# A change to a kernel

A Trainium2 kernel in raw Bass. Each change is traced through the code before it is run; then its result is given, and at the end why.

## The inputs

From the reference program:

~~~python
D_MODEL = 1024
BATCH = 1
SEQ = 512
DEPTH = 2
CHUNK = 64
N_META = 16
HEAD_DIM = 64
N_Q_HEADS = D_MODEL // HEAD_DIM
N_KV_HEADS = N_Q_HEADS // 4
GROUP = N_Q_HEADS // N_KV_HEADS
WINDOW = 128
WINDOW_CHUNKS = WINDOW // CHUNK
CONV_CH = D_MODEL
CONV_K = 31
D_FF = ((8 * D_MODEL // 3 + 127) // 128) * 128
Q_W = N_Q_HEADS * HEAD_DIM
KV_W = N_KV_HEADS * HEAD_DIM
P_IN = 2 * CONV_CH + Q_W + 2 * KV_W + 2 * D_MODEL
EPS = 1e-6
NEG = -1e30
kernel_name = "hybrid_conformer_swa_sink_meta"
_drawn_inputs = setup_inputs
def setup_inputs(seed: int = 0) -> dict:
    key = jax.random.key(seed)
    ks = jax.random.split(key, 24)
    nrm = lambda k, shape, s: jax.random.normal(k, shape, jnp.float32) * s
    gain = lambda k, shape: 1.0 + nrm(k, shape, 0.05)
    return {
        "x": nrm(ks[0], (BATCH, SEQ, D_MODEL), 1.0),
        "meta_tokens": nrm(ks[1], (N_META, D_MODEL), 1.0),
        "ffn1_norm": gain(ks[2], (DEPTH, D_MODEL)),
        "ffn1_w_in": nrm(ks[3], (DEPTH, D_MODEL, 2 * D_FF), D_MODEL ** -0.5),
        "ffn1_w_out": nrm(ks[4], (DEPTH, D_FF, D_MODEL), D_FF ** -0.5),
        "mix_norm": gain(ks[5], (DEPTH, D_MODEL)),
        "w_in": nrm(ks[6], (DEPTH, D_MODEL, P_IN), D_MODEL ** -0.5),
        "gate_bias": nrm(ks[7], (DEPTH, 2 * D_MODEL), 0.02),
        "conv_w": nrm(ks[8], (DEPTH, CONV_K, CONV_CH), CONV_K ** -0.5),
        "conv_b": nrm(ks[9], (DEPTH, CONV_CH), 0.02),
        "conv_ln_g": gain(ks[10], (DEPTH, CONV_CH)),
        "conv_ln_b": nrm(ks[11], (DEPTH, CONV_CH), 0.02),
        "conv_w_out": nrm(ks[12], (DEPTH, CONV_CH, D_MODEL), CONV_CH ** -0.5),
        "q_norm": gain(ks[13], (DEPTH, HEAD_DIM)),
        "k_norm": gain(ks[14], (DEPTH, HEAD_DIM)),
        "attn_sinks": nrm(ks[15], (DEPTH, N_Q_HEADS), 0.5),
        "attn_w_out": nrm(ks[16], (DEPTH, Q_W, D_MODEL), Q_W ** -0.5),
        "w_out": nrm(ks[17], (DEPTH, D_MODEL, D_MODEL), D_MODEL ** -0.5),
        "ffn2_norm": gain(ks[18], (DEPTH, D_MODEL)),
        "ffn2_w_in": nrm(ks[19], (DEPTH, D_MODEL, 2 * D_FF), D_MODEL ** -0.5),
        "ffn2_w_out": nrm(ks[20], (DEPTH, D_FF, D_MODEL), D_FF ** -0.5),
    }
def setup_inputs(seed=0):
    import zlib
    import numpy as np
    out = dict(_drawn_inputs(seed))
    spreads = {}
    factors = {'gate_bias': 8.0,
     'conv_b': 3.191,
     'conv_ln_b': 6.589,
     'q_norm': 8.0,
     'k_norm': 8.0,
     'attn_sinks': 8.0}
    for name, (base, spread) in spreads.items():
        noise = np.random.default_rng([zlib.crc32(name.encode()), seed]).standard_normal(out[name].shape)
        drawn = base * np.exp(spread * noise) if base else spread * noise
        out[name] = __import__('jax').numpy.asarray(drawn.astype(out[name].dtype))
    for name, factor in factors.items():
        out[name] = (out[name] * factor).astype(out[name].dtype)
    return out
~~~

## The kernel

This version passes the check below. Parts that the changes do not touch are left out, as marked.

~~~python
from contextlib import ExitStack
import concourse.bass as bass
from concourse import mybir
F32, F32R = mybir.dt.float32, mybir.dt.float32r
ACT = mybir.ActivationFunctionType
ALU = mybir.AluOpType
AX = mybir.AxisListType
P = 128
DEPTH, D, SEQ, META = 2, 1024, 512, 16
CHUNK, HD, CONV_K = 64, 64, 31
FF = 2816
NT = META + SEQ
NH = NT // 2
LAST = DEPTH - 1
KD, KF = D // P, FF // P
CHUNKS = ((0, 7), (7, 14), (14, KF))
STAGES = 2 * DEPTH
KP = KD // 2
# ... lines 19 to 31 left out
ROWS = R_CW + CONV_K
TB_GATE, TB_CONV = R_GA * DEPTH, R_CW * DEPTH
A, B, GA, GB = "a", "b", "ga", "gb"
# ... lines 35 to 53 left out
U_A, U_S12, U_S43, U_A22 = (0, 8), (2, 10), (4, 12), (6, 7)
BASE_UNITS, MORE_UNITS = 8, 6
T1, T3, T2, T4, B21, B22, B11 = range(7)
PRODUCT = {"P1": (U_A, 0, B11), "P2": (U_A, 1, B21), "P3": (U_S43, 0, B22), "P4": (U_A22, 0, T4),
# ... lines 58 to 107 left out
REGION = regions()
# ... lines 109 to 129 left out
def freed(j, part):
    s, c, i = chunk_of(j)
    product = {"A": "P2", "S12": "P6", "S43": "P7", "A22": "P4"}[part]
# ... lines 133 to 137 left out
    if after_mixer:
        m = {"A": 6, "S12": 7, "S43": 5, "A22": 4}[part]
        return USED["mix", s // 2, B_MO + m] if i or part == "A22" else 0
    if i == 0:
        return USED[product, j - 1]
    if part == "A22":
        return USED[product, j - 3]
    s, c, _ = chunk_of(j - 2)
    return USED["out", s, c, {"A": 6, "S12": 7, "S43": 5}[part]]
# ... lines 147 to 150 left out
def mix_freed(l, n):
# ... lines 152 to 155 left out
    if REGION[(2 * l + 1) * KF - 1] == 0:
# ... lines 157 to 169 left out
def build(nc, x, params, qk_gain, sinks, pairs, outs7, outs8, mixes, out):
    rows = lambda w: w.rearrange("l (k p) n -> p l k n", p=P)
    ctx = ExitStack()
    with ctx:
        def sb(name, shape, dt=F32, at=ctx):
            return at.enter_context(nc.sbuf_tensor(name, shape, dt))
        def sem(name):
            return ctx.enter_context(nc.semaphore(name))
        resid = sb("resid", [P, KD, NT])
        shared = ExitStack()
        x7h, x7l = sb("x7h", [P, KP, 7 * NH], F32R, shared), sb("x7l", [P, KP, 7 * NH], F32R, shared)
        tmp = sb("tmp", [P, 8 * NH], at=shared)
# ... lines 182 to 184 left out
        wha = sb("wha", [P, BASE_UNITS, KP, P], F32R)
        whole = ExitStack()
        wfa = sb("wfa", [P, BASE_UNITS, KP, P], at=whole)
        whole.close()
        wla = sb("wla", [P, BASE_UNITS, KP, P], F32R)
# ... lines 190 to 193 left out
        prm = sb("prm", [P, KD, DEPTH * ROWS])
        lp = sb("lp", [P, KD, ROWS])
        gnext = sb("gnext", [P, KD])
        qk = sb("qk", [HD, 4])
        gkq = sb("gkq", [HD, DEPTH])
        lgkq = sb("lgkq", [HD, 1])
        sink = sb("sink", [P, DEPTH, GROUPS, 2])
# ... lines 201 to 208 left out
        whb = sb("whb", [P, MORE_UNITS, KP, P], F32R, ffn)
        whole = ExitStack()
        wfb = sb("wfb", [P, MORE_UNITS, KP, P], at=whole)
        whole.close()
        wlb = sb("wlb", [P, MORE_UNITS, KP, P], F32R, ffn)
        raw = sb("raw", [P, 2, 4 * KP, P], at=ffn)
# ... lines 215 to 226 left out
        sb("spare", [P, (MORE_UNITS * 2 * KP * P + 8 * KP * P) - (KD * NT + U_SLOTS * (CONV_K - 1 + NT)
                         + 2 * (PAD + NT) + 2 * NT + NCH * HD + 4 * P)], at=mix)
        gates_at = ExitStack()
        ga, gb = sb("ga", [P, KD, NT], at=gates_at), sb("gb", [P, KD, NT], at=gates_at)
# ... lines 231 to 234 left out
        acc_m, sq_m = pflat[:, 0:NT], pflat[:, NT:3 * NT].rearrange("p (s n) -> p s n", s=2)
# ... lines 236 to 266 left out
        def units(bufs, u, n):
            t, u = (bufs[0], u) if u < BASE_UNITS else (bufs[1], u - BASE_UNITS)
            return t[:, u:u + n, :, :].rearrange("p u k c -> p (u k) c")
        hi_units, lo_units, f32_units = (wha, whb), (wla, wlb), (wfa, wfb)
        def of_pair(j):
            post = j // KF == STAGES - 1
            return first(post), half(post)
        def x_bank(j):
            _, c, i = chunk_of(j)
            n = CHUNKS[c][1] - CHUNKS[c][0]
            return (ptr, po[:, 2, :], po[:, 3, :])[(n - 1 - i) % 3][:, 0:of_pair(j)[1]]
        def y_bank(j):
            return pov[:, 0:of_pair(j)[1]]
        def z_bank(j):
            return po[:, 0, 0:of_pair(j)[1]]
# ... lines 282 to 287 stand in the diff
            last = s * KF + CHUNKS[c][1] - 1
            return (s * len(CHUNKS) + c) * KD + m + 1, OUT_UNITS[1 - REGION[last]][m % 3], CHUNKS[c][1] - CHUNKS[c][0]
        def out_load(s, c, m):
            return (s * len(CHUNKS) + c) * (3 if m % 3 < 2 else 2) + m // 3 + 1
        def mix_units(bufs, n):
            return units(bufs, MIX_UNITS[n % 4], 2)
        def mix_turn(l, n):
            return n % 4, (l * NBLK + n) // 4 + 1
        def x7_stage(s):
            return s
        def two(ap):
            return ap.rearrange("p (h n) -> p h n", h=2)
        def two1(ap):
            return ap.rearrange("p k (h n) -> p (k h) n", h=2)
# ... lines 302 to 307 stand in the diff
        ob_in, ob_hi, ob_lo = [sem(f"ob_in{s}") for s in range(3)], sem("ob_hi"), sem("ob_lo")
        b_done, t_step, x7_hi, x7_lo = sem("b_done"), sem("t_step"), sem("x7_hi"), sem("x7_lo")
        e1_done, e5_done, e6_done = sem("e1_done"), sem("e5_done"), sem("e6_done")
        c11_taken, c12_taken = sem("c11_taken"), sem("c12_taken")
        c22_taken, c21_taken = sem("c22_taken"), sem("c21_taken")
        gate_done, h_done = sem("gate_done"), sem("h_done")
        ffn_taken, res_done = sem("ffn_taken"), sem("res_done")
        blk_used = sem("blk_used")
        out_taken = sem("out_taken")
        x_in = [sem(f"x_in{k}") for k in range(KD)]
        par_in = sem("par_in")
        const_done, halves_done = sem("const_done"), sem("halves_done")
        gkq_done = sem("gkq_done")
        x_hi, x_sq, x_lo = sem("x_hi"), sem("x_sq"), sem("x_lo")
        acc_done = sem("acc_done")
# ... lines 323 to 353 left out
                return l * GROUPS * NPOS + g * (NPOS - 1) + pos - 1
            return (l * GROUPS + g) * NPOS + pos
        def o_from(l, b):
            return tok0(max(b * SB, lead(l)))
        def short(l, g, i):
            return l == LAST and (i < 2 or i > 2 and FILL[g][i - 3][0] in (GA, GB))
        @block.sync
        def _(sp):
            def load_x(k):
                sp.dma_start(resid[:, k, :], x[:, k, :]).then_inc(x_in[k], 16)
            def load_pair(j):
                j0, j1 = run_of(j)
# ... lines 366 to 371 stand in the diff
                sp.dma_start(raw[:, j % 2, 0:KP, :], pairs[j, :, 0:KP, :]).then_inc(raw22_in[j % 2], 16)
            def load_out(s, c, m):
                count, u, k = out_block(s, c, m)
                sp.wait_ge(blk_used, out_freed(s, c, m))
                n = count - 1 - (s * len(CHUNKS) + c) * KD
                i = s * len(CHUNKS) + c
                src = outs8[s * KD + n, :, :, :] if k == KD else outs7[(i - s) * KD + n, :, :, :]
                sp.dma_start(units(f32_units, u, 2)[:, 0:k, :], src).then_inc(ob_in[m % 3], 16)
            def stage(s):
                for c, (ta, tb) in enumerate(CHUNKS):
                    for t in range(ta, tb):
                        j = s * KF + t
                        if j + 2 < run_of(j)[1]:
                            load_pair(j + 2)
                        if t == tb - 2:
                            load_out(s, c, 0)
                        if t == tb - 1:
                            load_out(s, c, 1)
# ... lines 390 to 397 stand in the diff
                stage(2 * l)
                for g in range(GROUPS):
                    sp.wait_ge(kn_ready, l * GROUPS + g + 1)
                    sp.dma_start(kn[HD:P, PAD:], kn[0:HD, PAD:]).then_inc(kn_dup, 16)
                sp.wait_ge(blk_used, USED["mix", l, B_CONV])
                load_pair((2 * l + 1) * KF)
                load_pair((2 * l + 1) * KF + 1)
                stage(2 * l + 1)
            for m in range(KD):
                sp.wait_ge(res_done, (STAGES * len(CHUNKS) - 1) * KD + m + 1)
                sp.dma_start(out[:, m, :], resid[:, m, META:]).then_inc(fin_out, 16)
            sp.wait_ge(fin_out, 16 * KD)
        @block.gpsimd
        def _(pool):
            nc.gpsimd.memset(eps64[:, :], HD * EPS).then_inc(const_done, 1)
            nc.gpsimd.memset(ident[:, :], 0.0).then_inc(const_done, 1)
            nc.gpsimd.memset(ones[:, :], 1.0).then_inc(const_done, 1)
            nc.gpsimd.memset(eps1[:, :], EPS).then_inc(const_done, 1)
            pool.wait_ge(const_done, 4)
# ... lines 417 to 427 stand in the diff
                pool.wait_ge(blk_used, mix_freed(l, n))
                pool.dma_start(mix_units(hi_units, n), mixes[l * NBLK + n, :, :, :]).then_inc(w_hi[n % 4], 16)
            def mix_lo(l, n):
                pool.wait_ge(w_neg, l * NBLK + n + 1)
                pool.dma_start(mix_units(lo_units, n), mixes[l * NBLK + n, :, :, :], accum_op=ALU.add)\
                    .then_inc(w_lo[n % 4], 16)
            def stage(s):
                for c, (ta, tb) in enumerate(CHUNKS):
                    j0, j1 = s * KF + ta, s * KF + tb
                    more = j1 < run_of(j0)[1]
                    for j in range(j0, j1):
                        if j + 2 < j1:
                            base_lo(j + 2)
                        if j + 1 < j1:
                            base22_lo(j + 1)
                    if more:
# ... lines 444 to 452 stand in the diff
                mix_lo(l, 0)
                mix_hi(l, 1)
                for n in range(2, NBLK):
                    mix_hi(l, n)
                    mix_lo(l, n - 1)
                    if n == B_MO + 5:
                        base_lo((2 * l + 1) * KF)
                mix_lo(l, NBLK - 1)
                base22_lo((2 * l + 1) * KF)
                base_lo((2 * l + 1) * KF + 1)
                stage(2 * l + 1)
# ... lines 464 to 470 stand in the diff
                if n >= NBLK:
                    return
                s, turn = mix_turn(l, n)
                act.wait_ge(w_hi[s], turn * 16)
                func(mix_units(lo_units, n), mix_units(hi_units, n).bitcast(F32), ACT.Copy, scale=-1.0)\
                    .then_inc(w_neg, 1)
            def base_hi(j):
                act.wait_ge(raw_in[j % 2], 16 * (j // 2 + 1))
                if freed(j, "A"):
# ... lines 480 to 485 stand in the diff
                act.wait_ge(raw22_in[j % 2], 16 * (j // 2 + 1))
                if freed(j, "A22"):
# ... lines 488 to 493 stand in the diff
            def sum_hi(j, part):
                act.wait_ge(s_sum, 4 * j + 2 * part + 2)
                u = (U_S12, U_S43)[part][REGION[j]]
                func(units(hi_units, u, 2), units(f32_units, u, 2), ACT.Copy).then_inc(s_hi, 1)
            def out_hi(s, c, m):
                if m >= KD:
                    return
                _, u, k = out_block(s, c, m)
                act.wait_ge(ob_in[m % 3], 16 * out_load(s, c, m))
                func(units(hi_units, u, 2)[:, 0:k, :], units(f32_units, u, 2)[:, 0:k, :], ACT.Copy).then_inc(ob_hi, 1)
            def copy_e1(j):
                act.wait_ge(blk_used, USED["P1", j])
# ... lines 506 to 510 left out
                func(scratch(j)[3], z_bank(j), ACT.Copy).then_inc(e5_done, 1)
            def copy_e6(j):
                act.wait_ge(blk_used, USED["P6", j])
                act.wait_ge(c11_taken, j + 1)
                func(scratch(j)[4], x_bank(j), ACT.Copy).then_inc(e6_done, 1)
            def silu(j):
                act.wait_ge(gate_done, 2 * j + 2)
                act.wait_ge(h_done, j)
                func(scratch(j)[1], scratch(j)[0], ACT.Silu).then_inc(silu_done, 1)
            def inner_hi(j):
                act.wait_ge(h_done, j + 1)
                a, w = of_pair(j)
                func(hh[:, chunk_of(j)[2], a:a + 2 * w], scratch(j)[2], ACT.Copy, scale=-1.0).then_inc(h_hi, 1)
# ... lines 524 to 539 stand in the diff
            def x_parts(l, which, m, s, gain):
                act.wait_ge(acc_done, norm(l, which) * (KD + 2) + m + 1)
                xm = resid[:, m, :]
                func(xh[:, m, :], xm, ACT.Identity, scale=gain).then_inc(x_hi, 1)
                func(sq_m[:, s, :], xm, ACT.Square).then_inc(x_sq, 1)
            def gain_of(row, m):
                if row is None:
                    return gnext[:, bass.ds(m, 1)]
                return lp[:, bass.ds(m, 1), row:row + 1].rearrange("p a b -> p (a b)")
            def std(l, which):
                act.wait_ge(stat_ready, norm(l, which) + 1)
                post = drops(l, which)
                func(cols(t0[:, :], post), bank(pstat, post), ACT.Sqrt, bias=eps1[:, :], scale=1.0 / D)\
                    .then_inc(std_ready, 1)
            def outer(l, m, which, row):
                lw, ww = (l, which) if which < 3 else (l + 1, 0)
                if lw == DEPTH:
# ... lines 557 to 562 left out
            def ffn(l, f):
                s = 2 * l + f
                last_chunk = len(CHUNKS) - 1
                for c, (ta, tb) in enumerate(CHUNKS):
                    j0, j1 = s * KF + ta, s * KF + tb
                    more = j1 < run_of(j0)[1]
                    for j in range(j0, j1):
# ... lines 570 to 574 left out
                        if j + 2 < j1:
                            base_hi(j + 2)
                        elif j + 1 == j1:
                            out_hi(s, c, 0)
                            if more:
                                base_hi(j1)
# ... lines 581 to 588 left out
                        if j + 1 < j1:
                            base22_hi(j + 1)
# ... lines 591 to 595 left out
                    if more:
                        sum_hi(j1, 0)
                        base22_hi(j1)
                        sum_hi(j1, 1)
                    for m in range(KD):
                        if m:
                            out_hi(s, c, m + 2)
                        if m == KD - 1 and more:
                            base_hi(j1 + 1)
                        if c == last_chunk:
                            if f == 0 and m == 0:
                                act.wait_ge(lay, l + 1)
                            if f == 0 and m in (5, 7):
                                neg(l, B_MIX + (m - 5) // 2)
                            act.wait_ge(res_done, out_block(s, c, m)[0])
# ... lines 611 to 628 stand in the diff
                if i == (lead(l) if b == 0 else 0):
                    act.wait_ge(m_ready, (l * GROUPS + g) * NBAT + b + 1)
                for h in range(2):
                    scale, bias = qrms[:, b * SB + i, h:h + 1], negm[:, i, h:h + 1]
                    at = (2 * i + h) * WK
                    func(pw[:, (b + 1) % 2, at:at + WK], score(i, h),
                         ACT.Exp, scale=scale, bias=bias, accum_out=psum[:, i, h:h + 1])
                if i == SB - 1:
                    func(sexp[:, :, :], sdif[:, :, :], ACT.Exp).then_inc(exp_done, 1)
            def take_pt(l, g, pos):
                if pos < lead(l):
                    return
                n = place(l, g, pos)
# ... lines 642 to 661 left out
            def fill_tanh(l, g, i):
# ... lines 663 to 668 left out
                else:
                    buf, row = (ga, R_GA) if kind == GA else (gb, R_GB)
# ... lines 671 to 673 left out
            def square_q(l, g, j):
                act.wait_ge(out_taken, tile(l, T_MIX) + g * GB_N + j + 3)
                a = first(l == LAST)
                func(qsq[:, a:, j], qb[:, a:, j], ACT.Square).then_inc(qsq_ready, 1)
            for l in range(DEPTH):
                ffn(l, 0)
                for g in range(GROUPS):
# ... lines 681 to 699 left out
                    func(t0[0:HD, :], kvp[0:HD, PAD:], ACT.Square).then_inc(ksq_ready, 1)
# ... lines 701 to 743 left out
                for k in range(KD):
                    act.wait_ge(ln_d, l * KD + k + 1)
                    act.wait_ge(ln_acc, l * LN_SUMS + KD - 1 + max(k - 1, 0))
                    func(sq_m[:, k % 2, a:], cv[:, k, a:], ACT.Square).then_inc(ln_sq, 1)
# ... lines 748 to 768 left out
                for m in range(KD):
                    neg(l, B_MO + 3 + m)
                    if m == 1:
                        base_hi(j0)
# ... lines 773 to 776 left out
                    if m == 5:
                        base22_hi(j0)
                    if m == 7:
                        base_hi(j0 + 1)
# ... lines 781 to 784 left out
        def _(pe):
            mm, tr = nc.tensor.matmul, nc.tensor.transpose
            def products(l, n, out_slot, kt, mh_, ml_, begin=True, last=True, before=None, mid=None,
                         k0=0, done=True, post=False):
                s, turn = mix_turn(l, n)
                wh, wl = mix_units(hi_units, n), mix_units(lo_units, n)
# ... lines 791 to 804 left out
            def seventh(name, j, bank, begin=True, ks=range(KP), before=None):
                part, at, operand = PRODUCT[name]
                u, w = part[REGION[j]] + at, of_pair(j)[1]
                hi, lo = units(hi_units, u, 1), units(lo_units, u, 1)
                cols7 = slice(operand * w, (operand + 1) * w)
                for kp in ks:
                    if before:
                        before(kp)
                    for p, (a, b) in enumerate(((hi, x7h), (hi, x7l), (lo, x7h))):
                        ins = mm(bank, a[:, kp, :], b[:, kp, cols7], start=begin and kp == 0 and p == 0,
                                 stop=kp == KP - 1 and p == 2, skip_group_check=True)
                if KP - 1 in ks:
                    ins.then_inc(blk_used, 1)
            def free(l, t):
                pe.wait_ge(out_taken, tile(l, t) + 1)
            def stat(l, which):
                acc = acc_m
                pe.wait_ge(acc_done, (norm(l, which) + 1) * (KD + 2))
                for h, t, width in pieces(drops(l, which)):
                    ins = mm(pstat[:, h, 0:width], ones[:, :], acc[:, t:t + width], start=True, stop=True)
                ins.then_inc(stat_ready, 1)
            def x_tile(l, which):
                return lambda k: pe.wait_ge(x_lo, l * KD + k + 1)
            def late_products(j):
                pe.wait_ge(s_lo, 2 * j + 2)
                pe.wait_ge(e6_done, j + 1)
# ... lines 831 to 837 stand in the diff
                count, u, n = out_block(s, c, m)
                hi, lo = units(hi_units, u, 2), units(lo_units, u, 2)
                j0 = s * KF + CHUNKS[c][0]
                post = s == STAGES - 1
                for k in ks:
                    if m == 0 and k >= n - 2:
                        pe.wait_ge(h_lo, j0 + k + 1)
                    for p, (a, b) in enumerate(((hi, hh), (hi, hl), (lo, hh))):
                        for h, t, width in pieces(post):
                            ins = mm(po[:, 2 * ps(m) + h, 0:width], a[:, k, :], b[:, k, t:t + width],
                                     start=k == 0 and p == 0, stop=k == n - 1 and p == 2, skip_group_check=True)
                if n - 1 in ks:
                    ins.then_inc(blk_used, 1)
            def ffn(l, f):
                s, which = 2 * l + f, 2 * f
                for c, (ta, tb) in enumerate(CHUNKS):
                    j0, j1 = s * KF + ta, s * KF + tb
                    before_c = (s * len(CHUNKS) + c) * KD
                    def bank_free(m):
                        if c == 0 and s % 2:
                            pe.wait_ge(out_taken, tile(l, T_MO) + m + 3)
                        elif c or s:
                            pe.wait_ge(ffn_taken, before_c - KD + m + 1)
                    for j in range(j0, j1):
                        X, Y, Z = x_bank(j), y_bank(j), z_bank(j)
                        opening = j == s * KF
                        if j == j0:
# ... lines 865 to 871 stand in the diff
                            seventh("P1", j, X, ks=early, before=x7(1))
                            if j:
                                pe.wait_ge(c11_taken, j)
                            seventh("P2", j, Y, ks=early, before=x7(1))
                            pe.wait_ge(s_lo, 2 * j + 1)
                            bank_free(7)
                            if j:
                                pe.wait_ge(c12_taken, j)
                            seventh("P5", j, Z, ks=early, before=x7(2))
                            late = range(KP - 1, KP)
                            seventh("P1", j, X, ks=late, before=x7(1))
                            seventh("P2", j, Y, ks=late, before=x7(1))
# ... lines 884 to 1026 left out
            for l in range(DEPTH):
# ... lines 1028 to 1031 left out
                def ln_sum(count, done):
                    pe.wait_ge(ln_acc, l * LN_SUMS + count)
                    for h, t, width in pieces(post):
                        ins = mm(pstat[:, h, 0:width], ones[:, :], acc_m[:, t:t + width],
# ... lines 1036 to 1048 left out
                    products(l, B_MO + m, ps(m), KD, mh, ml, post=post,
                             before=(lambda k: pe.wait_ge(mg_lo, l * KD + k + 1)) if m == 0 else None)
                ffn(l, 1)
        @block.vector
        def _(dve):
            tt, ts, stt = nc.vector.tensor_tensor, nc.vector.tensor_scalar, nc.vector.scalar_tensor_tensor
            flat = lambda ap: ap.rearrange("p k n -> p (k n)")
            def at(ap, m, t=0):
                return flat(ap[:, bass.ds(m, 1), t:])
            for h in range(2):
                for half in range(2):
                    nc.vector.memset(halves[h * HD:(h + 1) * HD, half:half + 1], float(h == half))\
                        .then_inc(halves_done, 1)
# ... lines 1062 to 1069 stand in the diff
                stt(xl[:, m, :], resid[:, m, :], gain, xh[:, m, :].bitcast(F32), ALU.mult, ALU.subtract)\
                    .then_inc(x_lo, 1)
                add_squares(n, m, 0)
            def add_squares(n, m, t):
                dve.wait_ge(x_sq, n * KD + m + 1)
                dve.wait_ge(acc_done, n * (KD + 2) + m + 2)
                tt(acc_m[:, t:], acc_m[:, t:], sq_m[:, m % 2, t:], ALU.add).then_inc(acc_done, 1)
            def x7_operands(l, which, s, m):
# ... lines 1078 to 1090 stand in the diff
                stt(part(T2), part(T1), -1.0, part(B22), ALU.mult, ALU.subtract).then_inc(t_step, 1)
                dve.wait_ge(t_step, 4 * k + 3)
                stt(part(T4), part(T2), -1.0, part(B21), ALU.mult, ALU.subtract).then_inc(t_step, 1)
# ... lines 1094 to 1100 stand in the diff
            def sum12(j):
                dve.wait_ge(raw_in[j % 2], 16 * (j // 2 + 1))
                dve.wait_ge(raw22_in[j % 2], 16 * (j // 2 + 1))
                tile4 = lambda i: raw[:, j % 2, i * KP:(i + 1) * KP, :]
                s12 = units(f32_units, U_S12[REGION[j]], 2)
                if freed(j, "S12"):
                    dve.wait_ge(blk_used, freed(j, "S12"))
                tt(s12[:, 0:KP, :], tile4(0), tile4(3), ALU.add).then_inc(s_sum, 1)
                dve.wait_ge(s_sum, 4 * j + 1)
                tt(s12[:, KP:, :], tile4(1), s12[:, 0:KP, :], ALU.add).then_inc(s_sum, 1)
            def sum43(j):
                tile4 = lambda i: raw[:, j % 2, i * KP:(i + 1) * KP, :]
                s12 = units(f32_units, U_S12[REGION[j]], 2)
                s43 = units(f32_units, U_S43[REGION[j]], 2)
                if freed(j, "S43"):
                    dve.wait_ge(blk_used, freed(j, "S43"))
                dve.wait_ge(s_sum, 4 * j + 2)
                tt(s43[:, 0:KP, :], tile4(2), s12[:, KP:, :], ALU.add).then_inc(s_sum, 1)
                tt(s43[:, KP:, :], tile4(1), tile4(3), ALU.add).then_inc(s_sum, 1)
            def sum_lo(j, part):
                dve.wait_ge(s_hi, 2 * j + part + 1)
                if part == 0:
                    dve.wait_ge(s_sum, 4 * j + 3)
                u = (U_S12, U_S43)[part][REGION[j]]
                tt(units(lo_units, u, 2), units(f32_units, u, 2), units(hi_units, u, 2).bitcast(F32), ALU.subtract)\
                    .then_inc(s_lo, 1)
            def out_lo(s, c, m):
                if m >= KD:
                    return
                count, u, k = out_block(s, c, m)
                dve.wait_ge(ob_hi, count)
                tt(units(lo_units, u, 2)[:, 0:k, :], units(f32_units, u, 2)[:, 0:k, :],
# ... lines 1133 to 1147 stand in the diff
                                      single[:, :, :, bass.ds(l, 1)].rearrange("p k r o -> p k (r o)"))
                nc.vector.tensor_copy(lp[:, :, R_GA:R_CW], prm[:, :, bass.ds(l * 2 + TB_GATE, 2)])
                nc.vector.tensor_copy(lp[:, :, R_CW:], prm[:, :, bass.ds(l * CONV_K + TB_CONV, CONV_K)])
                if l < LAST:
                    nc.vector.tensor_copy(gnext[:, :], prm[:, :, bass.ds(l + R_FFN1 * DEPTH + 1, 1)].rearrange(
                        "p k o -> p (k o)"))
                nc.vector.tensor_copy(lgkq[:, :], gkq[:, bass.ds(l, 1)])
                nc.vector.tensor_copy(lsink[:, :, :], sink[:, bass.ds(l, 1), :, :].rearrange(
                    "p l g h -> p (l g) h")).then_inc(lay0, 1)
                dve.wait_ge(lay0, l + 1)
                ts(lsink[:, :, :], lsink[:, :, :], -1.0, None, ALU.mult)
                ts(lp[:, :, R_GA:R_GB + 1], lp[:, :, R_GA:R_GB + 1], 0.5, None, ALU.mult).then_inc(lay, 1)
                dve.wait_ge(lay, l + 1)
# ... lines 1161 to 1166 left out
            def gate(j, h):
# ... lines 1168 to 1170 left out
                if h == 0:
# ... lines 1172 to 1174 left out
                    tt(g, y_bank(j), copy, ALU.add).then_inc(c11_taken, 1)
# ... lines 1176 to 1179 left out
                else:
                    dve.wait_ge(blk_used, USED["P3", j])
                    dve.wait_ge(e6_done, j + 1)
                    tt(g, z_bank(j), copy, ALU.add).then_inc(c12_taken, 1)
                    dve.wait_ge(c12_taken, j + 1)
                tt(g, g, rms[:, a + h * w:a + (h + 1) * w], ALU.mult).then_inc(gate_done, 1)
            def up2(j):
# ... lines 1187 to 1191 left out
                tt(scratch(j)[2][:, w:], x_bank(j), scratch(j)[3], ALU.add).then_inc(c22_taken, 1)
            def inner(j):
# ... lines 1194 to 1197 left out
                tt(h[:, 0:w], x_bank(j), silu[:, 0:w], ALU.mult).then_inc(c21_taken, 1)
                dve.wait_ge(c22_taken, j + 1)
                tt(h[:, w:], h[:, w:], silu[:, w:], ALU.mult).then_inc(h_done, 1)
            def inner_lo(j):
# ... lines 1202 to 1204 left out
                stt(hl[:, i, a:a + 2 * w], scratch(j)[2], -1.0, hh[:, i, a:a + 2 * w].bitcast(F32), ALU.mult,
                    ALU.subtract).then_inc(h_lo, 1)
            def ffn(l, f):
                s = 2 * l + f
                post = s == STAGES - 1
                for c, (ta, tb) in enumerate(CHUNKS):
                    j0, j1 = s * KF + ta, s * KF + tb
                    more = j1 < run_of(j0)[1]
                    for j in range(j0, j1):
# ... lines 1214 to 1220 left out
                        if j + 1 < j1:
                            sum43(j + 1)
# ... lines 1223 to 1241 left out
                    if last and lw < DEPTH:
                        nc.vector.memset(acc_m, 0.0).then_inc(acc_done, 2)
                    for m in range(KD):
                        if m == 0 and more:
                            sum43(j1)
# ... lines 1247 to 1254 left out
                        stt(cols(t0[:, :], post), slot(ps(m), post), 0.5, cols(rms[:, :], post), ALU.mult, ALU.mult)\
# ... lines 1256 to 1258 left out
                        tt(resid[:, m, a:], resid[:, m, a:], t0[:, a:], ALU.add).then_inc(res_done, 1)
                        if last and f == 0:
                            x_lo_part(l, 1, m, m % 2, lp[:, m, R_MIX:R_MIX + 1])
                        elif last and lw < DEPTH:
                            x7_operands(lw, 0, s + 1, m)
            def mixer_out(l):
                j0 = (2 * l + 1) * KF
                post = l == LAST
                nc.vector.memset(acc_m, 0.0).then_inc(acc_done, 2)
                for m in range(KD):
                    if m == 1:
                        sum12(j0)
                        sum43(j0)
# ... lines 1272 to 1274 left out
                    stt(cols(resid[:, m, :], post), slot(ps(m), post), 0.5, cols(resid[:, m, :], post), ALU.mult,
                        ALU.add).then_inc(out_taken, 1)
                    x7_operands(l, 2, 2 * l + 1, m)
            def taps(l, begin, last):
                a = first(l == LAST)
                for j, k in ORDER[begin:last]:
                    u = ub[:, j % U_SLOTS, k + a:k + NT]
                    w = lp[:, j, R_CW + k:R_CW + k + 1]
                    if k == 0:
                        dve.wait_ge(u_ready, l * KD + j + 1)
                        ts(cv[:, j, a:], u, w, lp[:, j, R_CB:R_CB + 1], ALU.mult, ALU.add).then_inc(conv_step, 1)
                    else:
                        dve.wait_ge(conv_step, l * KD * CONV_K + STEP_OF[j, k - 1])
                        stt(cv[:, j, a:], u, w, cv[:, j, a:], ALU.mult, ALU.add).then_inc(conv_step, 1)
            def take(l, g, i):
# ... lines 1290 to 1295 left out
                else:
                    kind, j = FILL[g][i - 3]
                    if kind == A:
                        if j >= U_SLOTS:
                            dve.wait_ge(conv_step, l * KD * CONV_K + STEP_OF[j - U_SLOTS, CONV_K - 1])
                        stt(two(ub[:, j % U_SLOTS, CONV_K - 1:]), slot(ps(n)), 0.5, two(rms[:, :]),
                            ALU.mult, ALU.mult).then_inc(out_taken, 1)
                        return
                    dst = t1[:, :] if kind == B else (ga if kind == GA else gb)[:, j, :]
                post = short(l, g, i)
                tt(cols(dst, post), slot(ps(n), post), cols(rms[:, :], post), ALU.mult).then_inc(out_taken, 1)
            def glu(l, g, i):
# ... lines 1308 to 1312 left out
                stt(u, t1[:, :], 1.0, u, ALU.add, ALU.mult).then_inc(u_ready, 1)
                return 1
            def head_rms(l, g):
# ... lines 1316 to 1320 left out
                ts(nqrms[:, :, :], qrms[:, :, :], -1.0, None, ALU.mult)
                nc.vector.reciprocal(t0[0:HD, :], t0[0:HD, :]).then_inc(krms_ready, 1)
                dve.wait_ge(krms_ready, n + 1)
                stt(kn[0:HD, PAD:], kvp[0:HD, PAD:], lgkq[:, :], t0[0:HD, :], ALU.mult, ALU.mult)\
                    .then_inc(kn_ready, 1)
            MAX_STEPS, DEN_STEPS = 2, 2
            def row_max(l, g, b):
# ... lines 1328 to 1338 left out
                tt(negm[:, :, :], smax[:, :, :], nqrms[:, b * SB:(b + 1) * SB, :], ALU.mult)\
# ... lines 1340 to 1342 left out
                tt(negm[:, :, :], negm[:, :, :], ns, ALU.min).then_inc(neg_step, 1)
                dve.wait_ge(neg_step, n + 1)
                tt(sdif[:, :, :], negm[:, :, :], ns, ALU.subtract).then_inc(m_ready, 1)
            def norm_p(l, g, b):
                n = (l * GROUPS + g) * NBAT + b
                dve.wait_ge(exp_done, n + 1)
                tt(rden[:, :, :], psum[:, :, :], sexp[:, :, :], ALU.add).then_inc(den_step, 1)
# ... lines 1350 to 1355 left out
                tt(w[:, r:, :], w[:, r:, :], rd[:, r:, :].to_broadcast([P, 2 * SB - r, WK]), ALU.mult)\
                    .then_inc(p_ready, 1)
            def o_lo_part(l, g, b):
# ... lines 1359 to 1362 left out
                tt(al[:, js, a:z], src, ah[:, js, a:z].bitcast(F32), ALU.subtract).then_inc(o_lo, 1)
            for l in range(DEPTH):
# ... lines 1365 to 1402 left out
                def take_att(m):
                    ready(l, B_ATT + m)
                    stt(cols(gb[:, m, :], post), cols(gb[:, m, :], post), 1.0, slot(ps(m), post), ALU.add, ALU.mult)\
# ... lines 1406 to 1413 left out
                for k in range(1, KD):
                    if k > 1:
                        dve.wait_ge(ln_acc, n + k - 1)
                    tt(acc_m[:, a:], cv[:, 0, a:] if k == 1 else acc_m[:, a:], cv[:, k, a:], ALU.add)\
# ... lines 1418 to 1423 left out
                for k in range(KD + 1):
                    if k < KD:
                        stt(cols(cv[:, k, :], post), bank(pstat, post), -1.0 / D, cols(cv[:, k, :], post), ALU.mult,
                            ALU.add).then_inc(ln_d, 1)
                    if k:
                        dve.wait_ge(ln_sq, l * KD + k)
                        if k == 1:
                            nc.vector.tensor_copy(acc_m[:, a:], sq_m[:, 0, a:]).then_inc(ln_acc, 1)
                        else:
                            dve.wait_ge(ln_acc, n + KD - 1 + k - 1)
                            tt(acc_m[:, a:], acc_m[:, a:], sq_m[:, (k - 1) % 2, a:], ALU.add).then_inc(ln_acc, 1)
# ... lines 1435 to 1441 left out
                for k in range(KD + 1):
                    if k < KD:
                        tt(cv[:, k, a:], cv[:, k, a:], rms[:, a:], ALU.mult).then_inc(ln_y, 1)
                    if k:
                        dve.wait_ge(ln_hi, l * KD + k)
                        tt(xl[:, k - 1, a:], cv[:, k - 1, a:], xh[:, k - 1, a:].bitcast(F32), ALU.subtract)\
# ... lines 1448 to 1452 left out
                for m in range(KD):
# ... lines 1454 to 1456 left out
                    stt(cols(t1[:, :], post), cols(ga[:, m, :], post), 1.0, slot(ps(m), post), ALU.add, ALU.mult)\
                        .then_inc(out_taken, 1)
                    dve.wait_ge(out_taken, tile(l, T_CONV) + m + 3)
                    tt(t1[:, a:], t1[:, a:], gb[:, m, a:], ALU.add).then_inc(mg_sum, 1)
                    dve.wait_ge(mg_hi, l * KD + m + 1)
                    tt(ml[:, m, a:], t1[:, a:], mh[:, m, a:].bitcast(F32), ALU.subtract).then_inc(mg_lo, 1)
                mixer_out(l)
                ffn(l, 1)
def laid_out(inputs):
# ... lines 1466 to 1469 left out
    rows += [f["gate_bias"].reshape(2 * DEPTH, D), f["conv_w"].reshape(DEPTH * CONV_K, D)]
# ... lines 1471 to 1474 left out
    for l in range(DEPTH):
# ... lines 1476 to 1484 left out
    heads = f["attn_sinks"].reshape(DEPTH, GROUPS, 2, 2).transpose(2, 0, 1, 3)
    return {
        "x": tiles(np.concatenate([f["meta_tokens"], f["x"][0]])),
        "params": tiles(np.concatenate(rows)),
# ... lines 1489 to 1508 left out
~~~

## The check

Each version is built for the chip and then run in the instruction-level simulator with its race detector on. The run must end, and the outputs must be finite and agree with the reference within bounds. A version can fail by a data race, a semaphore race, a deadlock, NaN or inf, wrong values, a read of memory that it has not written, or a refusal by the build. The simulator fills memory that was never written with NaN and refuses most reads of bytes that still belong to an earlier tile.

## Change 1, to the kernel above

~~~diff
--- before.py
+++ after.py
@@ -282,6 +282,10 @@
         def scratch(j):
             w = of_pair(j)[1]
             return tmp[:, 0:2 * w], tmp[:, 2 * w:4 * w], tmp[:, 4 * w:6 * w], tmp[:, 6 * w:7 * w], tmp[:, 7 * w:8 * w]
+        def x7_scratch(s, kp):
+            if s == 0 and kp % 2:
+                return ga[:, 0:KP, :].rearrange("p k n -> p (k n)")
+            return tmp[:, :]
         def ps(n):
             return (n + 1) % 2
         def out_block(s, c, m):
@@ -302,6 +306,7 @@
         w_hi, w_neg = [sem(f"w_hi{s}") for s in range(4)], sem("w_neg")
         w_lo = [sem(f"w_lo{s}") for s in range(4)]
         raw_in, raw22_in = [sem(f"raw_in{s}") for s in range(2)], [sem(f"raw22_in{s}") for s in range(2)]
+        prm_in, first_lo = sem("prm_in"), sem("first_lo")
         a_hi, a_neg, a_lo = sem("a_hi"), sem("a_neg"), [sem(f"a_lo{s}") for s in range(2)]
         a22_hi, a22_neg, a22_lo = sem("a22_hi"), sem("a22_neg"), [sem(f"a22_lo{s}") for s in range(2)]
         s_sum, s_hi, s_lo = sem("s_sum"), sem("s_hi"), sem("s_lo")
@@ -366,6 +371,8 @@
                 if j - 2 >= j0:
                     sp.wait_ge(a_hi, j - 1)
                     sp.wait_ge(s_sum, 4 * (j - 1))
+                if j == 2:
+                    sp.wait_ge(first_lo, 2)
                 sp.dma_start(raw[:, j % 2, KP:4 * KP, :], pairs[j, :, KP:4 * KP, :]).then_inc(raw_in[j % 2], 16)
                 if j - 2 >= j0:
                     sp.wait_ge(a22_hi, j - 1)
@@ -390,8 +397,10 @@
                             load_out(s, c, 2)
                     for m in range(KD - 3):
                         load_out(s, c, m + 3)
+            load_x(0)
+            load_x(1)
             load_pair(0)
-            for k in range(KD):
+            for k in range(2, KD):
                 load_x(k)
             load_pair(1)
             for l in range(DEPTH):
@@ -417,11 +426,11 @@
             nc.gpsimd.affine_select(out=ident[:, :], in_=ident[:, :], compare_op=ALU.not_equal, fill=1.0,
                                     base=0, pattern=[[-1, P]], channel_multiplier=1).then_inc(const_done, 1)
             def base_lo(j):
-                pool.wait_ge(a_neg, j + 1)
+                pool.wait_ge(a_neg, j)
                 pool.dma_start(units(lo_units, U_A[REGION[j]], 2), pairs[j, :, KP:3 * KP, :], accum_op=ALU.add)\
                     .then_inc(a_lo[j % 2], 16)
             def base22_lo(j):
-                pool.wait_ge(a22_neg, j + 1)
+                pool.wait_ge(a22_neg, j)
                 pool.dma_start(units(lo_units, U_A22[REGION[j]], 1), pairs[j, :, 0:KP, :], accum_op=ALU.add)\
                     .then_inc(a22_lo[j % 2], 16)
             def mix_hi(l, n):
@@ -444,9 +453,25 @@
                         base_lo(j1)
                         base22_lo(j1)
                         base_lo(j1 + 1)
-            base_lo(0)
-            base22_lo(0)
-            base_lo(1)
+            def squares(m):
+                pool.wait_ge(x_in[m], 16)
+                pool.wait_ge(acc_done, m + 1)
+                nc.gpsimd.tensor_tensor(sq_m[:, m % 2, :], resid[:, m, :], resid[:, m, :], ALU.mult).then_inc(x_sq, 1)
+                pool.wait_ge(x_sq, m + 1)
+                pool.wait_ge(acc_done, m + 2)
+                nc.gpsimd.tensor_tensor(acc_m, acc_m, sq_m[:, m % 2, :], ALU.add).then_inc(acc_done, 1)
+            pool.wait_ge(a_hi, 1)
+            nc.gpsimd.tensor_tensor(units(lo_units, U_A[REGION[0]], 2), raw[:, 0, KP:3 * KP, :],
+                                    units(hi_units, U_A[REGION[0]], 2).bitcast(F32), ALU.subtract)\
+                .then_inc(first_lo, 1)
+            for m in range(KD):
+                squares(m)
+                if m == 3:
+                    base_lo(1)
+            pool.wait_ge(a22_hi, 1)
+            nc.gpsimd.tensor_tensor(units(lo_units, U_A22[REGION[0]], 1), raw[:, 0, 0:KP, :],
+                                    units(hi_units, U_A22[REGION[0]], 1).bitcast(F32), ALU.subtract)\
+                .then_inc(first_lo, 1)
             for l in range(DEPTH):
                 stage(2 * l)
                 mix_hi(l, 0)
@@ -464,7 +489,7 @@
         @block.scalar
         def _(act):
             func = nc.scalar.activation
-            act.dma_start(prm[:, :, :], params).then_inc(par_in, 16)
+            act.dma_start(prm[:, :, :], params).then_inc(prm_in, 16)
             act.dma_start(qk[:, :], qk_gain).then_inc(par_in, 16)
             act.dma_start(sink[:, :, :, :], sinks).then_inc(par_in, 16)
             def neg(l, n):
@@ -480,6 +505,8 @@
                     act.wait_ge(blk_used, freed(j, "A"))
                 hi = units(hi_units, U_A[REGION[j]], 2)
                 func(hi, raw[:, j % 2, KP:3 * KP, :], ACT.Copy).then_inc(a_hi, 1)
+                if j == 0:
+                    return
                 act.wait_ge(a_hi, j + 1)
                 func(units(lo_units, U_A[REGION[j]], 2), hi.bitcast(F32), ACT.Copy, scale=-1.0).then_inc(a_neg, 1)
             def base22_hi(j):
@@ -488,6 +515,8 @@
                     act.wait_ge(blk_used, freed(j, "A22"))
                 hi = units(hi_units, U_A22[REGION[j]], 1)
                 func(hi, raw[:, j % 2, 0:KP, :], ACT.Copy).then_inc(a22_hi, 1)
+                if j == 0:
+                    return
                 act.wait_ge(a22_hi, j + 1)
                 func(units(lo_units, U_A22[REGION[j]], 1), hi.bitcast(F32), ACT.Copy, scale=-1.0)\
                     .then_inc(a22_neg, 1)
@@ -524,16 +553,19 @@
             def x7_parts(l, which, s, m, gain):
                 n = norm(l, which)
                 a, w = of_pair(s * KF)
-                act.wait_ge(acc_done, n * (KD + 2) + m + 1)
                 kp, odd = divmod(m, 2)
-                if m > 1:
-                    act.wait_ge(x7_lo, (s * KP + kp) * 2)
+                tmp = x7_scratch(s, kp)
+                if s:
+                    act.wait_ge(acc_done, n * (KD + 2) + m + 1)
+                if m > (1 if s else 3):
+                    act.wait_ge(x7_lo, (s * KP + kp - (s == 0)) * 2)
                 func(tmp[:, 4 * w:6 * w] if odd else tmp[:, 6 * w:8 * w], resid[:, m, a:], ACT.Identity,
                      scale=gain).then_inc(b_done, 1)
                 if odd:
                     act.wait_ge(b_done, s * KD + m + 1)
                     func(x7h[:, kp, 4 * w:7 * w], tmp[:, 4 * w:7 * w], ACT.Copy).then_inc(x7_hi, 1)
-                func(sq_m[:, m % 2, a:], resid[:, m, a:], ACT.Square).then_inc(x_sq, 1)
+                if s:
+                    func(sq_m[:, m % 2, a:], resid[:, m, a:], ACT.Square).then_inc(x_sq, 1)
                 if odd:
                     act.wait_ge(t_step, (s * KP + kp + 1) * 4)
                     func(x7h[:, kp, 0:4 * w], tmp[:, 0:4 * w], ACT.Copy).then_inc(x7_hi, 1)
@@ -611,18 +643,17 @@
                             outer(l, m, 1 if f == 0 else 3, R_MIX if f == 0 else None)
             act.wait_ge(const_done, CONSTS)
             func(negm[:, 0, 0:1], eps1[:, :], ACT.Copy).then_inc(pt_ready, 1)
-            act.wait_ge(par_in, 48)
-            base_hi(0)
+            act.wait_ge(prm_in, 16)
             for m in range(KD):
                 act.wait_ge(x_in[m], 16)
                 x7_parts(0, 0, 0, m, prm[:, m, R_FFN1 * DEPTH:R_FFN1 * DEPTH + 1])
                 if m == 1:
-                    base22_hi(0)
-                if m == 3:
-                    base_hi(1)
+                    base_hi(0)
                 if m == 5:
                     sum_hi(0, 0)
+            base22_hi(0)
             sum_hi(0, 1)
+            base_hi(1)
             def attn_exp(l, g, b, i):
                 if b == 0 and i < lead(l):
                     return
@@ -831,7 +862,7 @@
                 pe.wait_ge(c12_taken, j + 1)
                 seventh("P7", j, x_bank(j), begin=False)
             def last_product(j):
-                pe.wait_ge(a22_lo[j % 2], 16 * (j // 2 + 1))
+                pe.wait_ge(*((a22_lo[j % 2], 16 * ((j + 1) // 2)) if j else (first_lo, 2)))
                 pe.wait_ge(c22_taken, j + 1)
                 seventh("P4", j, x_bank(j), begin=False)
             def out_products(s, c, m, ks):
@@ -865,7 +896,7 @@
                             bank_free(6)
                         if j > 2:
                             pe.wait_ge(c21_taken, j - 2)
-                        pe.wait_ge(a_lo[j % 2], 16 * (j // 2 + 1))
+                        pe.wait_ge(*((a_lo[j % 2], 16 * ((j + 1) // 2)) if j else (first_lo, 1)))
                         if opening:
                             x7 = lambda part: lambda kp: pe.wait_ge(x7_lo, (s * KP + kp) * 2 + part)
                             early = range(KP - 1)
@@ -1062,8 +1093,6 @@
             nc.vector.memset(acc_m, 0.0).then_inc(acc_done, 2)
             nc.vector.memset(sdif[:, :, :], 0.0).then_inc(out_taken, 2)
             nc.vector.memset(smax[:, :, :], 0.0).then_inc(o_lo, 1)
-            dve.wait_ge(par_in, 48)
-            tt(gkq[:, :], qk[:, 0:DEPTH], qk[:, DEPTH:], ALU.mult).then_inc(gkq_done, 1)
             def x_lo_part(l, which, m, s, gain):
                 n = norm(l, which)
                 dve.wait_ge(x_hi, l * KD + m + 1)
@@ -1078,13 +1107,15 @@
                 n = norm(l, which)
                 a, w = of_pair(s * KF)
                 kp, odd = divmod(m, 2)
-                part = lambda i, o=1: tmp[:, i * w:(i + o) * w]
+                scr7 = x7_scratch(s, kp)
+                part = lambda i, o=1: scr7[:, i * w:(i + o) * w]
                 b12 = part(7)
                 k = s * KP + kp
                 dve.wait_ge(b_done, s * KD + m + 1)
                 if not odd:
                     tt(part(T1), part(B11), b12, ALU.subtract).then_inc(t_step, 1)
-                    add_squares(n, m, a)
+                    if s:
+                        add_squares(n, m, a)
                     return
                 tt(part(T3), part(B22), b12, ALU.subtract).then_inc(t_step, 1)
                 dve.wait_ge(t_step, 4 * k + 1)
@@ -1094,7 +1125,8 @@
                 dve.wait_ge(x7_hi, 2 * k + 1)
                 tt(x7l[:, kp, 4 * w:7 * w], part(B21, 3), x7h[:, kp, 4 * w:7 * w].bitcast(F32), ALU.subtract)\
                     .then_inc(x7_lo, 1)
-                add_squares(n, m, a)
+                if s:
+                    add_squares(n, m, a)
                 dve.wait_ge(x7_hi, 2 * k + 2)
                 tt(x7l[:, kp, 0:4 * w], part(T1, 4), x7h[:, kp, 0:4 * w].bitcast(F32), ALU.subtract)\
                     .then_inc(x7_lo, 1)
@@ -1133,15 +1165,19 @@
                    units(hi_units, u, 2)[:, 0:k, :].bitcast(F32), ALU.subtract).then_inc(ob_lo, 1)
             for k in range(KD):
                 x7_operands(0, 0, 0, k)
-                if k == 4:
+                if k == 3:
                     sum12(0)
                     sum43(0)
-                if k == 6:
+                if k == 5:
                     sum_lo(0, 0)
             sum_lo(0, 1)
             def layer_params(l):
                 dve.wait_ge(x_sq, norm(l, 0) * KD + KD)
                 dve.wait_ge(x7_lo, (2 * l + 1) * KD)
+                if l == 0:
+                    dve.wait_ge(prm_in, 16)
+                    dve.wait_ge(par_in, 32)
+                    tt(gkq[:, :], qk[:, 0:DEPTH], qk[:, DEPTH:], ALU.mult).then_inc(gkq_done, 1)
                 dve.wait_ge(gkq_done, 1)
                 single = prm[:, :, 0:TB_GATE].rearrange("p k (r l) -> p k r l", l=DEPTH)
                 nc.vector.tensor_copy(lp[:, :, 0:R_GA],
~~~

### Trace

1. Hunks in order.
- `x7_scratch`: new scratch choice, `tmp` or `ga[:, 0:KP, :]` for stage 0 with odd `kp`.
- New semaphores `prm_in`, `first_lo`.
- `load_pair`: at `j == 2` also waits `first_lo` 2 before overwriting `raw[:, 0]`.
- SP prologue: `load_x(0)`, `load_x(1)`, `load_pair(0)`, then the other x tiles.
- `base_lo`/`base22_lo`: wait `a_neg`/`a22_neg` at `j`, not `j + 1`.
- Pool prologue: subtracts replace two accumulating DMAs for pair 0; `squares` fills `sq_m` and `acc_m`; `base_lo(1)` moves after m = 3.
- Act: `prm` load on `prm_in`; `base_hi(0)`/`base22_hi(0)` return early; `x7_parts` uses the new scratch and drops Square for s = 0; prologue reordered.
- PE: `a_lo` and `a22_lo` thresholds become `16 * ((j + 1) // 2)`, or `first_lo` for j = 0.
- DVE: the `gkq` product moves into `layer_params`; `x7_operands` uses the new scratch; sums come one tile earlier.

2. Size and naming of the scratch. `tmp` is 8·NH = 8·264 = 2112 fp32 per partition. `ga[:, 0:KP, :]` is 4·528 = 2112, contiguous, so `"p k n -> p (k n)"` gives the same shape. `x7_parts` binds a local `tmp` before any use of it; `x7_operands` uses `scr7`. `ga` is defined before `x7_scratch` is called. No allocation grows.

3. Is the two-slot reuse guarded? In stage 0, kp 0 and 2 use `tmp`, kp 1 and 3 use `ga`. The wait is `if m > (1 if s else 3)` with value `(kp - 1) * 2`. At m = 2 there is no wait and `ga` is fresh. At m = 4, kp = 2, `x7_lo` must reach 2: both low parts of kp 0 are done, so DVE has finished reading `tmp`. At m = 6, `x7_lo` 4 covers kp 1's reads of `ga`. DVE's own T1 write for kp 2 follows `b_done` 5, which Act issued after that wait, and Act's copies preceded `x7_lo` 2 through `x7_hi`. For s = 1 the old value `(s * KP + kp) * 2` remains. Covered.

4. Does `ga` overlay something live in stage 0? The declarations after `raw` are left out (215 to 226, 231 to 234). The `spare` tile pads the mixer set to `MORE_UNITS * 2 * KP * P + 8 * KP * P`, exactly the elements of `whb`, `wlb` and `raw`; so `ga` appears to start past these. A natural neighbour there is `hh`/`hl`, though the lines do not show it. If it is `hh`, the first write is `inner_hi(0)`, after `h_done` 1. That needs the products of j = 0, whose last k tile needs `x7_lo` 7 and then 8-level low parts on DVE, which itself precedes its `inner(0)` work in order. The last `ga` read is DVE's second x7l subtract of kp 3, earlier on that engine than `h_done`. With this overlay nothing collides; a different overlay cannot be read.

5. Pair 0's halves. Act `base_hi(0)` waits `raw_in[0]` 16, writes hi, increments `a_hi`. Pool waits `a_hi` 1, reads `raw[:, 0, KP:3 * KP, :]` and hi, writes lo. The raw bytes are ordered through Act's wait. Operands are [P, 8, 128] SBUF fp32 and an F32R output of the form DVE writes in `sum_lo`. Of the memories, the Trainium skill bars GpSimd only from PSUM. A22 is the same through `a22_hi` 1 with [P, 4, 128].

   `f32_units` seem to share bytes with the lo units (`wfa` is closed just before `wla`). Pool writes units 8, 9 and 7; the sums for region 1 sit at 10 and 12 (two units each). Disjoint.

6. Counts after skipping pair 0. `base_hi(1)` makes `a_neg` 1, and `base_lo(1)` waits 1; `base_lo(2)` waits 2. `a_lo[1]`: j = 1 waits 16·1, j = 3 waits 16·2, unchanged. `a_lo[0]`: the first increment is now j = 2, which waits 16·(3 // 2) = 16; j = 4 waits 16·2 = 32. The last pair, j = 87, waits 16·44 on slot 1, which has had 44 odd pairs. j = 86 waits 16·43, with 43 even pairs besides 0. All exact.

7. PE for j = 0 waits `first_lo` 1 before P1, and 2 in `last_product`. Could 2's increment come first? Both are increments of one engine's program, the second after all of `squares` and its waits. First subtract gives 1, second gives 2.

8. Raw slot 0 reuse. `load_pair(2)` waits `a_hi` 1, `s_sum` 4 and now `first_lo` 2, before either half is overwritten. Act's reads, DVE's sums and both Pool reads are covered. For later j the lo half comes by DMA from DRAM, so no Pool read of raw exists.

9. Pool squares. DVE's memset adds 2 to `acc_done`. At m = 0: waits 1, square, `x_sq` 1, waits `acc_done` 2, add, 3. At m = 3: waits `acc_done` 4, so adds 0 and 1 are done and slot 1 (used by m = 1) is free; then waits `x_sq` 4 and `acc_done` 5. At m = 7: waits 8, then 9, ends at 10 = KD + 2. `stat` for norm 0 waits (0 + 1)·10. `layer_params(0)` waits `x_sq` 8. The skill warns that consecutive Pool instructions are no barrier between cores; here each dependent one waits on its predecessor's semaphore.

   Are `acc_m` and `sq_m` in SBUF? PE takes `acc_m` as a moving operand, which comes from SBUF, and `sq_m` is the same `pflat`. Legal for Pool.

10. Mixed increments of `x_sq` and `acc_done`. DVE's memset apart, Pool raises them for norm 0, DVE and Act for later norms. The next `acc_done` is the memset at the end of the ffn, after `rms` from `std`, which followed PE's `stat` at 10. The next `x_sq` by Act follows that `acc_done`. No two writers overlap.

11. Can the prologue deadlock? Pool stops after m = 3 at `a_neg` 1. That is Act's `base_hi(1)`, now after the whole m loop. Does Act's loop need Pool? For s = 0 its `acc_done` wait and Square are gone; it needs `prm_in`, `x_in`, `t_step`, `x7_lo` and raw. DVE's matching path has both `add_squares` calls guarded by `if s`, so it does not wait on `x_sq` or `acc_done`. `sum12`/`sum43` at k = 3 need only raw 0, loaded early. Act's `sum_hi(0, 0)` after m = 5 needs `s_sum` 2, given at k = 3. DVE's `sum_lo(0, 0)` after k = 5 needs `s_hi` 1, from that call, and `s_sum` 3. Act at m = 6 needs `x7_lo` 4, given by k = 3. `sum_hi(0, 1)` needs `s_sum` 4; DVE's last `sum_lo` then passes.

    `base_hi(1)` needs raw slot 1, loaded by the SP prologue without waiting. Its `freed(1, "A")` cannot name PE work, because the old prologue ran it before any product could finish. Pool then completes the squares; `base22_hi(0)` preceded `base_hi(1)` on Act, so `first_lo` reaches 2, and SP passes `load_pair(2)`. No cycle.

12. Parameters. Act waits `prm_in` 16 before the gain AP of `prm`. `par_in` now totals 32, from `qk` and `sink`. DVE reads `qk`, `prm` and `sink` first in `layer_params(0)`, after both waits, and `gkq` after `gkq_done` 1. The early DVE code uses none of them. An unseen wait on `par_in` 48 would hang, but no printed line has one.

13. Removed neighbours on DVE. With `add_squares` gone, the first x7l subtract still follows `x7_hi` 2k + 1 and the second `x7_hi` 2k + 2, which Act gives only after `t_step` 4(k + 1). T1 to T4 are therefore complete before that read. The arithmetic is unchanged: for stage 0, `first` drops nothing, so full-width squares match the old ones.

14. Nothing printed fails. The riskiest new access is `ga` as scratch during stage 0; its reuse is closed by `act.wait_ge(x7_lo, (s * KP + kp - (s == 0)) * 2)`, with its overlay in left-out lines. Next is Pool blocking on `a_neg` 1 amid the squares, closed by Act and DVE no longer waiting on Pool for s = 0. The forecast is a pass.

Verdict before the run: it passes the check (chance of passing: 82 in 100).

### Result

The version passed the check.

## Why change 1 passed

A near version deadlocked:

~~~text
DeadlockException: Deadlock detected!
simulate(): machine quiescent with 21 timeline(s) still parked — deadlock:
  core 0 I-1712: parked on SemWait { wait: SyncWait { sync_type: semaphore, id: 131, ant_name: Some("t_step"), wait_mode: sem_ge_imm, wait_value: Some(16), wait_reg: None }, receive_overhead_ns: 8 }
  core 0 I-25039: parked on SemWait { wait: SyncWait { sync_type: semaphore, id: 122, ant_name: Some("s_sum"), wait_mode: sem_ge_imm, wait_value: Some(3), wait_reg: None }, receive_overhead_ns: 7 }
[cut]
~~~

From that version to this one (the hunks that bear on the fault; 6 others are left out):

~~~diff
--- before.py
+++ after.py
@@ -1169,7 +1168,7 @@
                 if k == 3:
                     sum12(0)
+                    sum43(0)
                 if k == 5:
                     sum_lo(0, 0)
-            sum43(0)
             sum_lo(0, 1)
             def layer_params(l):
~~~

The rule comes from the code: DVE runs its program in order, so a wait on `s_sum` placed before DVE's own increment is never met. `sum_lo(0, 0)` runs after k = 5 and waits `dve.wait_ge(s_sum, 4 * j + 3)`, which is 3. `sum12(0)` raises `s_sum` only to 2; the third and fourth increments are in `sum43(0)`. This version calls `sum43(0)` right after `sum12(0)` at k = 3, so `s_sum` can reach 4 before the wait. The kernel before the change was protected the same way: both sums at k = 4, `sum_lo(0, 0)` at k = 6.

The near version left `sum43(0)` after the loop. The message shows a wait on `s_sum` at 3, likely this `sum_lo`, and a wait on `t_step` at 16. The latter is likely Act's `(s * KP + kp + 1) * 4` for s = 0, kp = 3, because DVE never reaches k = 6 and 7 to finish T1 to T4. The message does not name the engines.

Pool closes no cycle: for s = 0 neither Act's loop nor DVE's waits on its `acc_done` or `x_sq`. The `ga` scratch is kept from early reuse by the `x7_lo` wait.

The trace in hindsight. The forecast was right. Step 11 decided it: it lists `sum_lo(0, 0)` as needing `s_hi` 1 and `s_sum` 3, and finds no cycle. It gives no source for the 3; that source, `sum43(0)` at k = 3, is exactly what the near version lacked. Step 4 rested on left-out declarations and a guess that `hh` is the neighbour, and step 5 on the unprinted value of `REGION[0]`; step 12 left an unseen `par_in` 48 wait open. The pass settles these for the simulated run, not for the chip.

To carry over. When calls are moved in an in-order engine's prologue, check for each semaphore wait that the increments it needs from the same engine come earlier in that engine's program, counted to the exact value.
